# A change to a kernel

A Trainium2 kernel in Tile for eight cores. Each change is traced through the code before it is run; then its result is given, and at the end why.

## The inputs

From the reference program:

~~~python
D_MODEL = 1024
BATCH = 1
SEQ = 512
DEPTH = 1
N_META = 16
EPS = 1e-6
ATT_HEADS = 8
ATT_HEAD_DIM = 64
ATT_WIDTH = ATT_HEADS * ATT_HEAD_DIM
Q_BLOCK = 128
HGRN_HEADS = 8
HGRN_K = 128
HGRN_V = 128
HGRN_KEY_WIDTH = HGRN_HEADS * HGRN_K
HGRN_WIDTH = HGRN_HEADS * HGRN_V
HGRN_CHUNK = 64
N_GROUPS = 4
EXPERTS_PER_GROUP = 8
N_EXPERTS = N_GROUPS * EXPERTS_PER_GROUP
TOP_K = 2
EXPERT_FF = 512
MOE_BLOCK = 128
IN_SIZES = (ATT_WIDTH, ATT_WIDTH, ATT_WIDTH, ATT_HEADS, HGRN_KEY_WIDTH, HGRN_KEY_WIDTH, HGRN_WIDTH, HGRN_WIDTH, D_MODEL, D_MODEL)
IN_WIDTH = sum(IN_SIZES)
kernel_name = 'hybrid_fox_hgrn2_hier_moe_block'
_drawn_inputs = setup_float32
def setup_float32(seed: int = 0) -> dict:
    key = jax.random.key(0)
    ks = jax.random.split(key, 18)
    n = jax.random.normal
    f32 = jnp.float32
    return {
        'x': n(ks[0], (BATCH, SEQ, D_MODEL), f32),
        'meta_tokens': n(ks[1], (N_META, D_MODEL), f32),
        'norm_mix_w': 1.0 + 0.02 * n(ks[2], (DEPTH, D_MODEL), f32),
        'w_in': n(ks[3], (DEPTH, D_MODEL, IN_WIDTH), f32) * D_MODEL ** -0.5,
        'attn_forget_b': 3.0 + 0.5 * n(ks[4], (DEPTH, ATT_HEADS), f32),
        'hgrn_lb_logits': 0.1 * n(ks[5], (DEPTH + 1, HGRN_KEY_WIDTH), f32),
        'hgrn_norm_w': 1.0 + 0.02 * n(ks[6], (DEPTH, HGRN_V), f32),
        'w_attn_out': n(ks[7], (DEPTH, ATT_WIDTH, D_MODEL), f32) * ATT_WIDTH ** -0.5,
        'w_hgrn_out': n(ks[8], (DEPTH, HGRN_WIDTH, D_MODEL), f32) * HGRN_WIDTH ** -0.5,
        'w_o': n(ks[9], (DEPTH, D_MODEL, D_MODEL), f32) * D_MODEL ** -0.5,
        'norm_ffn_w': 1.0 + 0.02 * n(ks[10], (DEPTH, D_MODEL), f32),
        'w_router_group': n(ks[11], (DEPTH, D_MODEL, N_GROUPS), f32) * D_MODEL ** -0.5,
        'b_router_group': 0.01 * n(ks[12], (DEPTH, N_GROUPS), f32),
        'w_router_expert': n(ks[13], (DEPTH, D_MODEL, N_EXPERTS), f32) * D_MODEL ** -0.5,
        'b_router_expert': 0.01 * n(ks[14], (DEPTH, N_EXPERTS), f32),
        'w_expert_in': n(ks[15], (DEPTH, N_EXPERTS, D_MODEL, 2 * EXPERT_FF), f32) * D_MODEL ** -0.5,
        'w_expert_out': n(ks[16], (DEPTH, N_EXPERTS, EXPERT_FF, D_MODEL), f32) * EXPERT_FF ** -0.5,
        'norm_final_w': 1.0 + 0.02 * n(ks[17], (D_MODEL,), f32),
    }
def setup_float32(seed=0):
    import zlib
    import numpy as np
    out = dict(_drawn_inputs(seed))
    spreads = {}
    factors = {'norm_mix_w': 2.969,
     'hgrn_norm_w': 16.431,
     'b_router_group': 26.597,
     'b_router_expert': 27.175,
     'norm_final_w': 8.239,
     'norm_ffn_w': 5.762}
    for name, (base, spread) in spreads.items():
        noise = np.random.default_rng([zlib.crc32(name.encode()), seed]).standard_normal(out[name].shape)
        drawn = base * np.exp(spread * noise) if base else spread * noise
        out[name] = jnp.asarray(drawn.astype(out[name].dtype))
    for name, factor in factors.items():
        out[name] = (out[name] * factor).astype(out[name].dtype)
    return out
def setup_inputs():
    return {k: jnp.asarray(v).astype(jnp.bfloat16) for k, v in setup_float32(0).items()}
~~~

## The kernel

This version passes the check below. Parts that the changes do not touch are left out, as marked.

~~~python
import contextlib
import concourse.bass as bass
import concourse.tile as tile
from concourse import mybir
F32 = mybir.dt.float32
BF = mybir.dt.bfloat16
FH = mybir.dt.float16
FR = mybir.dt.float32r
ALU = mybir.AluOpType
AF = mybir.ActivationFunctionType
AX = mybir.AxisListType
EPS = 1e-6
GROUPS = [list(range(8))]
R8 = ("core_a", "core_b", "hbm")
def input_shard_spec():
    return {}
def kernel(tc, ins, outs):
    nc = tc.nc
    V, S, P, T, Y = nc.vector, nc.scalar, nc.gpsimd, nc.tensor, nc.sync
    out = outs[0]
    with (
        tc.sbuf_pool(name="sb", bufs=1) as sb,
# ... lines 23 to 26 left out
    ):
        pools = [es.enter_context(tc.psum_pool(name="ps", bufs=2))]
        def bank(dt=F32, name="b", tag="t"):
            return pools[-1].tile([128, 512 if dt == F32 else 1024], dt, tag=tag, name=name)
        def st(shape, dt=F32, name=None):
            return sb.tile(shape, dt, name=name)
        K = 1024
        def ot(off, shape, dt, name):
            return ov.tile(shape, dt, name=name, offset=off)
        def tt(name):
            return tp.tile([128, 528], F32, tag="T", name=name)
        S.add_instruction(mybir.InstLoadActFuncSet(name=nc.get_next_instruction_name(), act_func_set_id=6, ins=[], outs=[]))
        pid = nc.partition_id()
# ... lines 40 to 43 left out
        def xload(qd, E=Y):
            cs_ = slice(qd * 256, qd * 256 + 256)
            E.dma_start(out=xt[:, :, cs_], in_=x[0, :, cs_].rearrange("(j p) c -> p j c", p=128))
# ... lines 47 to 49 left out
        S.dma_start(out=rows[0:8, :], in_=ins["norm_mix_w"][0, :].rearrange("(a p) -> a p", a=8))
        xload(3, S)
        S.dma_start(out=xm[:], in_=ins["meta_tokens"][:, :])
        w_in = ins["w_in"]
        wi = ot(48 * K, [128, 8, 961], BF, "wi")
        def wload(dst, base, n):
            Y.dma_start(
                out=wi[:, :, dst : dst + n],
                in_=w_in[0, :, bass.ds(pid * n + base, n)].rearrange("(k p) c -> p k c", p=128),
            )
# ... lines 60 to 62 left out
        Y.dma_start(out=rows[8:16, :], in_=ins["norm_ffn_w"][0, :].rearrange("(a p) -> a p", a=8))
        Y.dma_start(out=rows[16:17, :], in_=ins["hgrn_norm_w"][:, :])
        Y.dma_start(out=rows[17:19, :], in_=ins["hgrn_lb_logits"][:, bass.ds(pid * 128, 128)])
# ... lines 66 to 72 left out
        bfb = st([128, 1], BF, "bfb")
        Y.dma_start(out=bfb[:], in_=ins["attn_forget_b"][0:1, bass.ds(pid, 1)].to_broadcast([128, 1]))
        bff = st([128, 1], F32, "bff")
        P.tensor_copy(out=bff[:], in_=bfb[:])
        xown = st([128, 512], BF, "xown")
        for hf in range(2):
            Y.dma_start(out=xown[hf * 64 : hf * 64 + 64, :], in_=x[0, bass.ds(pid * 64, 64), hf * 512 : hf * 512 + 512])
        wat = ot(0, [128, 8, 1024], BF, "wat")
        for hf in range(2):
            Y.dma_start(out=wat[hf * 64 : hf * 64 + 64, :, :], in_=ins["w_attn_out"][0].rearrange("(h p) c -> p h c", p=64))
        whg = ot(16 * K, [128, 8, 1024], BF, "whg")
        Y.dma_start(out=whg[:], in_=ins["w_hgrn_out"][0].rearrange("(h p) c -> p h c", p=128))
        wo = ot(32 * K, [128, 8, 1024], BF, "wo")
        Y.dma_start(out=wo[:], in_=ins["w_o"][0].rearrange("(h p) c -> p h c", p=128))
        wr = st([128, 8, 36], BF, "wr")
        Y.dma_start(out=wr[:, :, 0:4], in_=ins["w_router_group"][0].rearrange("(k p) c -> p k c", p=128))
        Y.dma_start(out=wr[:, :, 4:36], in_=ins["w_router_expert"][0].rearrange("(k p) c -> p k c", p=128))
        brt = st([128, 36], BF, "brt")
        Y.dma_start(out=brt[:, 0:4], in_=ins["b_router_group"][0:1, :].to_broadcast([128, 4]))
        Y.dma_start(out=brt[:, 4:36], in_=ins["b_router_expert"][0:1, :].to_broadcast([128, 32]))
        wfb = st([128, 512], BF, "wfb")
        wlb = st([128, 512], BF, "wlb")
        nf = ins["norm_final_w"].rearrange("(a c) -> a c", a=1)
        for hf in range(2):
            Y.dma_start(out=wfb[hf * 64 : hf * 64 + 64, :], in_=ins["norm_ffn_w"][0:1, hf * 512 : hf * 512 + 512].to_broadcast([64, 512]))
            Y.dma_start(out=wlb[hf * 64 : hf * 64 + 64, :], in_=nf[0:1, hf * 512 : hf * 512 + 512].to_broadcast([64, 512]))
        we1, we2 = [], []
        def piece(e, i):
            if i < 2:
                Y.dma_start(out=we1[e][:, i * 4 : i * 4 + 4], in_=ins["w_expert_in"][0, bass.ds(pid + 8 * e, 1), i * 512 : i * 512 + 512].rearrange("e (k p) c -> p (e k) c", p=128))
            else:
                Y.dma_start(out=we2[e][:], in_=ins["w_expert_out"][0, bass.ds(pid + 8 * e, 1)].rearrange("e (k p) c -> p (e k) c", p=128))
        def late(parts, gate):
            for e, i in parts:
                t = we2[e] if i == 2 else we1[e]
                a = i * 4 if i < 2 else 0
                P.tensor_copy(out=t[0:1, a, 0:1], in_=gate)
                piece(e, i)
        we1.append(st([128, 8, 1024], BF, "we1_0"))
        we2.append(st([128, 4, 1024], BF, "we2_0"))
        for i in range(3):
            piece(0, i)
        we1.append(st([128, 8, 1024], BF, "we1_1"))
        epsc = st([128, 1], F32, "epsc")
        V.memset(epsc[:], EPS)
        epsk = st([128, 1], F32, "epsk")
        V.memset(epsk[:], EPS / 256)
        mhalf = st([128, 1], F32, "mhalf")
        P.memset(mhalf[:], -0.5)
        zf = st([128, 128], F32, "zf")
        P.memset(zf[:], 0.0)
        identf = st([128, 128], F32, "identf")
        P.affine_select(identf[:], zf[:], pattern=[[-1, 128]], compare_op=ALU.not_equal, fill=1.0, base=0, channel_multiplier=1)
        identb = st([128, 128], BF, "identb")
        P.tensor_copy(out=identb[:], in_=identf[:])
        identh = st([128, 128], FH, "identh")
        P.tensor_copy(out=identh[:], in_=identf[:])
        negm = st([128, 128], BF, "negm")
        P.affine_select(negm[:], zf[:], pattern=[[-1, 128]], compare_op=ALU.is_ge, fill=-1e30, base=0, channel_multiplier=1)
        of = st([128, 128], F32, "of")
        P.memset(of[:], 1.0)
        hmask = st([128, 64], F32, "hmask")
        for hf in range(2):
            sl = slice(hf * 64, hf * 64 + 64)
            P.affine_select(hmask[sl, :], of[sl, 0:64], pattern=[[1, 64]], compare_op=ALU.is_ge, fill=0.0, base=0, channel_multiplier=-1)
        oneh16 = st([128, 128], FH, "oneh16")
        P.memset(oneh16[:], 1.0)
        trone = st([128, 512], FH, "trone")
        P.memset(trone[:], 1.0)
        P.affine_select(trone[:, 0:128], of[:], pattern=[[1, 128]], compare_op=ALU.is_ge, fill=0.0, base=0, channel_multiplier=-1)
        tneg = st([16, 16], FH, "tneg")
        P.tensor_scalar(tneg[:], trone[0:16, 0:16], -1.0, None, ALU.add)
        smask = st([128, 528], BF, "smask")
        P.memset(smask[:], 1.0)
# ... lines 147 to 150 left out
        for hf in range(2):
# ... lines 152 to 155 left out
        for hf in range(2):
# ... lines 157 to 165 left out
        def B(i, dt=F32, name="b"):
            return pools[-1].tile([128, 512 if dt == F32 else 1024], dt, tag=f"B{i}", name=name, bufs=1)
# ... lines 168 to 173 left out
        qa = st([97, 512], FR, "qa")
# ... lines 175 to 177 left out
        zfa = st([128, 5], F32, "zfa")
# ... lines 179 to 191 left out
        HP = (hh, hl)
        def mm2(dst, lhs, rhs, u0=0, u1=16, last=16, **kw):
            for u in range(u0, min(u1, last)):
                i, k = u // 8, u % 8
                T.matmul(dst, lhs(k, i), rhs(k, i), start=(u == 0), stop=(u == last - 1), **kw)
        def wcol(c0, n=128):
            return lambda k, i: wi[:, k, c0 : c0 + n]
        def hcol(c0, n):
            return lambda k, i: HP[i][:, k, c0 : c0 + n]
        def trans(k):
            pt = B((3, 4, 6, 7, 2)[k % 5], BF, "pt")
            ks = slice(k * 128, k * 128 + 128)
            for j in range(4):
                T.transpose(pt[:, j * 128 : j * 128 + 128], xt[:, j, ks], identb[:])
            S.activation(hh[:, k, 0:512], pt[:, 0:512], AF.Copy, scale=cols[:, k : k + 1])
            V.scalar_tensor_tensor(hl[:, k, 0:512], pt[:, 0:512], cols[:, k : k + 1], hh[:, k, 0:512], ALU.mult, ALU.subtract)
        rst = st([128, 5], F32, "rst")
        pmx = B(5, BF, "pmx")
        def proj(i, c0, name, last=16):
            b = B(i, F32, name)
            def part(u0, u1):
                mm2(b[:], wcol(c0), hcol(0, 512), u0, u1, last, skip_group_check=True)
            return b, part
        def kstep(k):
            mm2(fh[:], wcol(128), hcol(0, 512), k, k + 1, skip_group_check=True)
# ... lines 217 to 231 left out
        qk, qk_part = proj(1, 0, "qk", 8)
# ... lines 233 to 242 left out
        V.tensor_tensor(out=xms[:], in0=pmx[:, 0:128].rearrange("p (k c) -> p k c", k=8), in1=cols[:, 0:8].unsqueeze(2).to_broadcast([128, 8, 16]), op=ALU.mult)
        V.tensor_copy(out=hh[:, :, 512:528], in_=xms[:])
        V.tensor_copy(out=cols[:, 8:19], in_=pmx[:, 264:275])
        V.tensor_tensor(out=hl[:, :, 512:528], in0=xms[:], in1=hh[:, :, 512:528], op=ALU.subtract)
        S.activation(rst[:], ss[:], AF.Ln, scale=1.0 / (1024 * 256), bias=epsk[:])
        S.activation(rst[:], rst[:], AF.Exp, scale=-0.5)
        rbc = st([128, 528], F32, "rbc")
        rsh = st([128, 5], FH, "rsh")
        rsl = st([128, 5], FH, "rsl")
        V.tensor_copy(out=rsh[:], in_=rst[:])
        V.tensor_tensor(out=rsl[:], in0=rst[:], in1=rsh[:], op=ALU.subtract)
# ... lines 254 to 260 left out
        V.tensor_tensor(out=dl[:], in0=cols[:, 18:19], in1=cols[:, 17:18], op=ALU.subtract)
# ... lines 262 to 267 left out
        P.tensor_tensor(out=wrp[:], in0=wr[:], in1=cols[:, 8:16].unsqueeze(2).to_broadcast([128, 8, 36]), op=ALU.mult)
# ... lines 269 to 272 left out
        def pv(j):
            n = 128 if j < 4 else 16
            b = pvb[j] = B(vbank[j], F32, f"pv{j}")
            mm2(b[0:n, 0:193], hcol(j * 128, n), wcol(384, 193), 0, 8, skip_group_check=True)
            mm2(b[0:n, 64:193], hcol(j * 128, n), wcol(448, 129), 8, 16, skip_group_check=True)
# ... lines 278 to 288 left out
        def pv_ev(j):
            n = 128 if j < 4 else 16
            b = pvb[j]
            S.activation(vv[0:n, j], b[0:n, 0:64], AF.Copy, scale=rst[0:n, j : j + 1])
            S.activation(vi[0:n, j], b[0:n, 64:192], AF.Copy, scale=rst[0:n, j : j + 1])
        def fa_ev(j):
            n = 128 if j < 4 else 16
            V.tensor_scalar(zfa[0:n, j : j + 1], pvb[j][0:n, 192:193], rst[0:n, j : j + 1], bff[0:n], ALU.mult, ALU.add)
        zfh = tt("zfh")
        V.tensor_tensor(out=zfh[:, 0:512], in0=fh[:], in1=rbc[:, 0:512], op=ALU.mult)
        V.tensor_tensor(out=zfh[:, 512:528], in0=pmt[:, 0:16], in1=rbc[:, 512:528], op=ALU.mult)
        sg = tt("sg")
        S.activation(sg[:], zfh[:], AF.Exp, scale=-1.0)
        pvt = B(3, F32, "pvt")
        for a, n in ((0, 128), (128, 65)):
            mm2(pvt[0:n, a : a + 16], wcol(384 + a, n), hcol(512, 16))
        f4 = ot(85 * K, [128, 2, 16], F32, "f4")
        S.copy(f4[:, 0], pvt[:, 0:16])
        S.copy(f4[0:65, 1], pvt[0:65, 128:144])
        pv(2)
        pvb[4] = B(vbank[4], F32, "pv4")
# ... lines 310 to 313 left out
        qh, qh_part = proj(0, 256, "qh")
        V.tensor_scalar(sg[:], sg[:], 1e18, 1.0, ALU.min, ALU.add)
        S.activation(sg[:], sg[:], AF.Ln)
        S.activation(sg[:], sg[:], AF.Exp, scale=-1.0)
        lf = tt("lf")
        S.activation(lf[:], sg[:], AF.Ln, scale=lbc[:, 1:2], bias=lbc[:, 0:1])
        kh = tt("kh")
        V.tensor_scalar(kh[:], sg[:], lbc[:, 2:3], lbc[:, 1:2], ALU.mult, ALU.add)
        bb = tt("bb")
        V.tensor_tensor_scan(bb[:], smask[:], lf[:], 0.0, ALU.mult, ALU.add)
        for j in (4, 1, 2, 3, 0):
            pv_ev(j)
        db = tt("db")
        bv = bb[:, 0:512].rearrange("p (n c) -> p n c", c=64)
        V.tensor_tensor(out=db[:, 0:512].rearrange("p (n c) -> p n c", c=64), in0=bv, in1=bv[:, :, 31:32].to_broadcast([128, 8, 64]), op=ALU.subtract)
        V.tensor_tensor(out=db[:, 512:528], in0=bb[:, 512:528], in1=bb[:, 519:520].to_broadcast([128, 16]), op=ALU.subtract)
        V.tensor_scalar(db[:], db[:], 80.0, -80.0, ALU.min, ALU.max)
        for j in (4, 1, 2, 3, 0):
            fa_ev(j)
        V.tensor_tensor(out=qa[0:64, :], in0=qk[0:64, :], in1=rbc[0:64, 0:512], op=ALU.mult)
        ki = tt("ki")
        S.activation(ki[:], db[:], AF.Exp, scale=-1.0)
        e1 = tt("e1")[:, 0:512]
        S.activation(e1[:], db[:, 0:512], AF.Exp)
        V.tensor_copy(out=cs[:, 0, 0:8], in_=bv[:, :, 31])
        V.tensor_copy(out=cs[:, 0, 8:9], in_=bb[:, 519:520])
        V.tensor_copy(out=cs[:, 1, 0:8], in_=bv[:, :, 63])
        V.tensor_copy(out=cs[:, 1, 8:9], in_=bb[:, 527:528])
        V.tensor_tensor(out=cs[:, 1], in0=cs[:, 1], in1=cs[:, 0], op=ALU.subtract)
        V.tensor_tensor(out=ki[:], in0=ki[:], in1=kh[:], op=ALU.mult)
        V.tensor_tensor(out=cs[:, 2, 0:7], in0=cs[:, 1, 0:7], in1=cs[:, 0, 1:8], op=ALU.add)
        V.tensor_tensor(out=cs[:, 2, 8:9], in0=cs[:, 1, 8:9], in1=cs[:, 0, 0:1], op=ALU.add)
        S.activation(cs[:, 2, :], cs[:, 2, :], AF.Exp)
        la = st([128, 5], F32, "la")
        lah = st([128, 5], FH, "lah")
        ab = st([128, 5], F32, "ab")
        V.tensor_tensor(out=ka[0:64, 0:512], in0=qk[64:128, :], in1=rbc[64:128, 0:512], op=ALU.mult)
        V.tensor_tensor(out=ka[0:64, 512:528], in0=pmt[64:128, 16:32], in1=rbc[64:128, 512:528], op=ALU.mult)
        V.scalar_tensor_tensor(ab[:], zfa[:], -1.0, zfa[:], ALU.mult, ALU.max)
        S.activation(ab[:], ab[:], AF.Exp, scale=-1.0)
        S.activation(ab[:], ab[:], AF.Ln, bias=1.0)
        V.scalar_tensor_tensor(la[:], zfa[:], 0.0, ab[:], ALU.min, ALU.subtract)
        V.tensor_scalar(lah[:], la[:], -8.0, 60000.0, ALU.mult, ALU.min)
        V.scalar_tensor_tensor(e1[:], rbc[:, 0:512], 128.0 ** -0.5, e1[:], ALU.mult, ALU.mult)
        qh_part(0, 16)
        pg, g_part = proj(6, 577, "pg")
        kit = ot(85 * K, [128, 5, 128], F32, "kit")
        pk = B(3, F32, "pk")
        for j in range(4):
            T.transpose(pk[:, j * 128 : j * 128 + 128], ki[:, j * 128 : j * 128 + 128], identf[:])
        pkm = B(4, F32, "pkm")
        T.transpose(pkm[0:16, 0:128], ki[:, 512:528], identf[:])
        S.copy(kit[0:16, 4], pkm[0:16, 0:128])
        S.copy(kit[:, 0:4], pk[:].rearrange("p (j c) -> p j c", j=4))
        g_part(0, 4)
        prow = B(1, F32, "prow")
        prw2 = B(5, F32, "prw2")
        T.matmul(prw2[64:65, 0:16], lah[0:16, 4:5], tneg[:], start=True, stop=True)
        for j in range(4):
            T.matmul(prow[64:65, j * 128 :], lah[:, j : j + 1], trone[:, 0 : 512 - j * 128], start=(j == 0), stop=(j == 3), skip_group_check=True)
        qi = tt("qi")[:, 0:512]
        V.tensor_tensor(out=qi[:], in0=qh[:], in1=e1[:], op=ALU.mult)
        S.copy(ka[64:65, 512:528], prw2[64:65, 0:16])
        S.copy(ka[64:65, 0:512], prow[64:65, :])
        V.tensor_tensor(out=ka[96:97, 512:528], in0=prw2[64:65, 0:16], in1=ka[64:65, 512:528], op=ALU.subtract)
        V.tensor_tensor(out=ka[96:97, 0:512], in0=prow[64:65, :], in1=ka[64:65, 0:512], op=ALU.subtract)
        st_sc = ot(92 * K, [128, 8, 128], F32, "st_sc")
        uu = ot(96 * K, [128, 7, 128], F32, "uu")
        pm = B(4, F32, "pm")
        T.matmul(pm[:, 0:128], kit[0:16, 4], vi[0:16, 4], start=True, stop=True)
        S.activation(st_sc[:, 0], pm[:, 0:128], AF.Copy, scale=cs[:, 2, 8:9])
        pkv = [B(7, F32, "pkv0"), B(2, F32, "pkv1")]
        for j in range(4):
# ... lines 387 to 392 left out
        def state(n):
            pv_ = pkv[n % 2][:, (n // 2) * 128 : (n // 2) * 128 + 128]
            if n == 0:
                V.tensor_tensor(out=uu[:, 0], in0=st_sc[:, 0], in1=pv_, op=ALU.add)
            else:
                V.scalar_tensor_tensor(uu[:, n], uu[:, n - 1], cs[:, 2, n - 1 : n], pv_, ALU.mult, ALU.add)
            S.activation(st_sc[:, n + 1], uu[:, n], AF.Copy, scale=cs[:, 2, n : n + 1])
        def scmask():
            for hf in range(2):
                sl = slice(hf * 64, hf * 64 + 64)
                V.tensor_tensor(out=sc[sl, :, hf, :], in0=psc[sl, 0:256].rearrange("p (j c) -> p j c", j=4), in1=hmask[sl, :].unsqueeze(1).to_broadcast([64, 4, 64]), op=ALU.mult)
        send = st([128, 8, 3, 64], BF, "send")
# ... lines 405 to 408 left out
        A = {}
        def a_scores(i):
            w = 128 * (i + 1)
            qs_ = qa[:, i * 128 : i * 128 + 128]
            b = B(sbank[i], F32, f"sco{i}")
            bm = b[:, w : w + 16] if i < 3 else B(5, F32, "scm")[:, 0:16]
            T.matmul(b[:, 0:w], qs_, ka[:, 0:w], start=True, stop=False)
            T.matmul(b[:, w - 128 : w], identb[:], negm[:], start=False, stop=True)
            T.matmul(bm, qs_, ka[:, 512:528], start=True, stop=True)
            A[i] = dict(b=b, bm=bm, w=w)
        def a_max(i):
            a = A[i]
            mx = a["mx"] = st([128, 1], F32, f"mx{i}")
            if i < 3:
                V.tensor_reduce(mx[:], a["b"][:, 0 : a["w"] + 16], AX.X, ALU.max)
                V.tensor_scalar(mx[:], mx[:], -0.125, None, ALU.mult)
            else:
                mm = st([128, 1], F32, "mm")
                V.tensor_reduce(mm[:], a["bm"], AX.X, ALU.max)
                V.tensor_reduce(mx[:], a["b"][:], AX.X, ALU.max)
                V.tensor_scalar(mx[:], mx[:], mm[:], -0.125, ALU.max, ALU.mult)
        def a_exp(i):
            a = A[i]
            b, bm, w, mx = a["b"], a["bm"], a["w"], a["mx"]
            sm = a["sm"] = st([128, 2], F32, f"sm{i}")
            pp = a["pp"] = tp.tile([128, 528], FH, tag="pp", name=f"pp{i}", bufs=4)
            if i < 3:
                S.activation(pp[:, 0 : w + 16], b[:, 0 : w + 16], AF.Exp, scale=0.125, bias=mx[:], accum_out=sm[:, 0:1])
            else:
                S.activation(pp[:, 0:w], b[:, 0:w], AF.Exp, scale=0.125, bias=mx[:], accum_out=sm[:, 0:1])
                S.activation(pp[:, w : w + 16], bm, AF.Exp, scale=0.125, bias=mx[:], accum_out=sm[:, 1:2])
        def a_norm(i):
            a = A[i]
            w, sm, pp = a["w"], a["sm"], a["pp"]
            rs = st([128, 1], F32, f"rs{i}")
            if i < 3:
                V.reciprocal(rs[:], sm[:, 0:1])
            else:
                V.tensor_tensor(out=rs[:], in0=sm[:, 0:1], in1=sm[:, 1:2], op=ALU.add)
                V.reciprocal(rs[:], rs[:])
            V.tensor_scalar(pp[:, 0 : w + 16], pp[:, 0 : w + 16], rs[:], None, ALU.mult)
        def a_trans(i):
            a = A[i]
            w, pp = a["w"], a["pp"]
            ptp = B(pbank[i], FH, f"ptp{i}")
            for j in range(i + 1):
                T.transpose(ptp[:, j * 128 : j * 128 + 128], pp[:, j * 128 : j * 128 + 128], identh[:])
            T.transpose(ptp[0:16, 512:640], pp[:, w : w + 16], identh[:])
            pT = a["pT"] = tp.tile([128, 5, 128], FH, tag="pT", name=f"pT{i}", bufs=2)
            V.tensor_copy(out=pT[:, 0 : i + 1], in_=ptp[:, 0:w].rearrange("p (j c) -> p j c", c=128))
            S.copy(pT[0:16, 4], ptp[0:16, 512:640])
        def a_out(i):
            pT = A[i]["pT"]
            poa = A[i]["po"] = B(obank[i], F32, f"poa{i}")
            for j in range(i + 1):
                T.matmul(poa[0:64, 0:128], vv[:, j], pT[:, j], start=(j == 0), stop=False)
            T.matmul(poa[0:64, 0:128], vv[0:16, 4], pT[0:16, 4], start=False, stop=True)
        def a_send(i):
            pav = A[i]["po"][0:64, 0:128].rearrange("p (s c) -> p s c", c=64)
            S.copy(send[0:64, 2 * i : 2 * i + 2, 2, :], pav)
            V.tensor_tensor(out=send[64:128, 2 * i : 2 * i + 2, 2, :], in0=pav, in1=send[0:64, 2 * i : 2 * i + 2, 2, :], op=ALU.subtract)
        psc = B(5, F32, "psc")
        for n in range(8):
            hf = n % 2
            T.matmul(psc[hf * 64 : hf * 64 + 64, (n // 2) * 64 : (n // 2) * 64 + 64], ki[:, n * 64 : n * 64 + 64], qi[:, n * 64 : n * 64 + 64], start=True, stop=True)
        state(0)
        state(1)
        g_part(4, 8)
        a_scores(0)
        a_scores(1)
        scmask()
        a_max(0)
        a_exp(0)
        state(2)
        state(3)
        a_scores(2)
        a_max(1)
# ... lines 486 to 490 left out
        a_norm(0)
        g_part(8, 16)
        a_max(2)
        a_exp(2)
        po = B(2, F32, "po")
        def hgrn_out(js):
            for j in js:
                T.matmul(po[:, j * 128 : j * 128 + 128], vi[:, j], sc[:, j].rearrange("p a c -> p (a c)"), start=True, stop=False)
                for hf in range(2):
                    n = 2 * j + hf
                    T.matmul(po[:, n * 64 : n * 64 + 64], st_sc[:, n], qi[:, n * 64 : n * 64 + 64], start=False, stop=(hf == 1))
# ... lines 502 to 509 left out
        V.tensor_tensor(out=gz[:], in0=pg[:], in1=rbc[:, 0:512], op=ALU.mult)
# ... lines 511 to 515 left out
        S.activation(osq[:], po[:], AF.Square)
        V.tensor_scalar(gz[:], gz[:], 1e18, 1.0, ALU.min, ALU.add)
        S.activation(gz[:], gz[:], AF.Ln)
        S.activation(gz[:], gz[:], AF.Exp, scale=-1.0)
        a_trans(2)
        a_out(1)
# ... lines 522 to 526 left out
        ors = tt("ors")[:, 0:512]
        S.activation(ors[:], pms[:], AF.Ln, bias=epsc[:])
        S.activation(ors[:], ors[:], AF.Exp, scale=-0.5)
        og = tt("og")[:, 0:512]
        V.scalar_tensor_tensor(og[:], po[:], cols[:, 16:17], gz[:], ALU.mult, ALU.mult)
# ... lines 532 to 535 left out
        V.tensor_tensor(out=og[:], in0=og[:], in1=ors[:], op=ALU.mult)
        ohv = og[:].rearrange("p (s c) -> p s c", c=64)
        S.copy(send[:, :, 0, :], ohv)
        a_out(3)
        a_send(2)
        V.tensor_tensor(out=send[:, :, 1, :], in0=ohv, in1=send[:, :, 0, :], op=ALU.subtract)
        a_send(3)
        with tc.collective(replica_groups=GROUPS, shared_outs=[recv[:]], sems=1) as cc:
            (r,) = cc.sems
            inc = cc.remote_dma_broadcast_einops(recv[:], send[:], remote_sem=r, rearrange="R p S a f -> S p R a f")
            tc.no_sync_barrier()
            late([(1, 0)], send[0:1, 0, 0, 0:1])
            cc.wait_inc(r, inc, acquire=[recv[:]])
        we2.append(ot(96 * K, [128, 4, 1024], BF, "we2_1"))
        for e in range(2, 4):
            o = (48 + 24 * (e - 2)) * K
            we1.append(ot(o, [128, 8, 1024], BF, f"we1_{e}"))
            we2.append(ot(o + 16 * K, [128, 4, 1024], BF, f"we2_{e}"))
        ga_part(6, 8)
        gb, gb_part = proj(2, 833, "gb")
        gb_part(0, 16)
        gsend = ot(81 * K, [128, 8, 2, 64], F32, "gsend")
        grecv = st([128, 8, 2, 64], F32, "grecv")
        for gi, b in ((0, ga), (1, gb)):
            gt = tt(f"gt{gi}")[:, 0:512]
            V.tensor_tensor(out=gt[:], in0=b[:], in1=rbc[:, 0:512], op=ALU.mult)
            S.activation(gt[:], gt[:], AF.Tanh, scale=0.5)
            V.tensor_scalar(gsend[:, :, gi, :], gt[:].rearrange("p (s c) -> p s c", c=64), 0.5, 0.5, ALU.mult, ALU.add)
        with tc.collective(replica_groups=GROUPS, shared_outs=[grecv[:]], sems=1) as cc:
            (r,) = cc.sems
            inc = cc.remote_dma_broadcast_einops(grecv[:], gsend[:], remote_sem=r, rearrange="R p S a f -> S p R a f")
            tc.no_sync_barrier()
            late([(1, 1), (2, 0), (2, 1)], gsend[0:1, 0, 0, 0:1])
            cc.wait_inc(r, inc, acquire=[grecv[:]])
        es.close()
        pools.append(es2.enter_context(tc.psum_pool(name="ps2", bufs=4, reuse_waits="tile")))
        es2.enter_context(tc.manual_schedule(engines={mybir.EngineType.PE, mybir.EngineType.DVE}))
        def X(dt=F32, name="x"):
            return bank(dt, name, "x")
        def Z(dt=F32, name="z"):
            return bank(dt, name, "z")
        mixh = st([128, 8, 64], BF, "mixh")
        mixl = st([128, 8, 64], BF, "mixl")
        for q in range(2):
# ... lines 580 to 597 left out
            V.tensor_tensor(out=t1[:], in0=t1[:], in1=t2[:], op=ALU.add)
            S.copy(mixh[:, qs], t1[:])
            if q == 0:
                P.tensor_tensor(out=mixl[:, qs], in0=t1[:], in1=mixh[:, qs], op=ALU.subtract)
            else:
                V.tensor_tensor(out=mixl[:, qs], in0=t1[:], in1=mixh[:, qs], op=ALU.subtract)
        ph = Z(F32, "ph")
        for q in range(2):
            for i, mx_ in enumerate((mixh, mixl)):
                for k in range(q * 4, q * 4 + 4):
                    for hf in range(2):
                        T.matmul(ph[hf * 64 : hf * 64 + 64, :], mx_[:, k], wo[:, k, hf * 512 : hf * 512 + 512], start=(k == 0 and i == 0), stop=(k == 7 and i == 1), skip_group_check=True)
        hm = st([128, 512], F32, "hm")
        sqm = tt("sqm")[:, 0:512]
# ... lines 612 to 619 left out
                T.transpose(pht[:, q * 128 : q * 128 + 128], hm[:, q * 128 : q * 128 + 128], identf[:])
        pqm = Z(F32, "pqm")
        for c in range(2):
            T.matmul(pqm[:, 0:1], pair[:].rearrange("p a b -> p (a b)"), ssm[:, c : c + 1], start=(c == 0), stop=(c == 1))
        hmT = tt("hmT")[:, 0:512].rearrange("p (q c) -> p q c", q=8)
        S.copy(hmT[:], pht[:].rearrange("p (q c) -> p q c", q=8))
        V.tensor_scalar(r2[:], pqm[:, 0:1], EPS, None, ALU.add)
        P.tensor_tensor(out=r2[:], in0=r2[:], in1=mhalf[:], op=ALU.pow)
        vo = [st([128, 256], BF, f"vo{c}") for c in range(2)]
        for c in range(2):
            cs_ = slice(c * 256, c * 256 + 256)
            V.scalar_tensor_tensor(vo[c][:], hm[:, cs_], r2[:], wfb[:, cs_], ALU.mult, ALU.mult)
        ev = [ot(c * 4 * K, [128, 8, 256], BF, f"ev{c}") for c in range(2)]
        eg = st([128, 8, 32], BF, "eg")
        pl = Z(F32, "pl")
        for k in range(8):
            for dup in range(2):
                T.matmul(pl[dup * 64 : dup * 64 + 64, 0:36], hmT[:, (k % 4) * 2 + k // 4], wrp[:, k, :], start=(k == 0), stop=(k == 7), skip_group_check=True)
        lg = st([128, 36], F32, "lg")
        V.scalar_tensor_tensor(lg[:], pl[:, 0:36], r2[:], brt[:], ALU.mult, ALU.add)
        gm = st([128, 8], F32, "gm")
        V.tensor_reduce(gm[:, 0:1], lg[:, 0:4], AX.X, ALU.max)
        gk = st([128, 4], F32, "gk")
        V.tensor_scalar(gk[:], lg[:, 0:4], gm[:, 0:1], -1e30, ALU.is_lt, ALU.mult)
        es = st([128, 4, 8], F32, "es")
        V.tensor_tensor(out=es[:], in0=lg[:, 4:36].rearrange("p (g e) -> p g e", g=4), in1=gk[:].unsqueeze(2).to_broadcast([128, 4, 8]), op=ALU.add)
        esf = es[:].rearrange("p g e -> p (g e)")
        t8 = st([128, 8], F32, "t8")
        V.max(t8[:], esf)
        mo = st([128, 32], BF, "mo")
        V.tensor_scalar(mo[:], esf, t8[:, 1:2], None, ALU.is_ge)
        V.tensor_scalar(gm[:, 1:2], gm[:, 0:1], -1.0, None, ALU.mult)
        with tc.collective(replica_groups=GROUPS, shared_outs=[ev[0][:], ev[1][:], eg[:]], sems=3) as cc:
            q = cc.sems
            order = ((ev[0], vo[0]), (eg, mo), (ev[1], vo[1]))
            incs = [cc.remote_dma_broadcast_einops(d[:], a[:], remote_sem=q[i], repeat="R p f -> S p R f") for i, (d, a) in enumerate(order)]
            tc.no_sync_barrier()
            late([(3, 0), (3, 1), (1, 2), (2, 2), (3, 2)], vo[1][0:1, 0:1])
            for i, (d, _) in enumerate(order):
                cc.wait_inc(q[i], incs[i], acquire=[d[:]])
        trf = tri[:].rearrange("p a b -> p (a b)")
        mr = st([128, 8], BF, "mr")
        with nc.allow_low_precision("counts of at most 4"):
            V.tensor_reduce(mr[:], mo[:].rearrange("p (g j) -> p j g", g=4), AX.X, ALU.add)
        keep = Z(F32, "keep")
        for i in range(16):
            T.matmul(keep[:, 0:256], vo[0][:, 0:128], vo[0][:], start=True, stop=True)
        eg4 = eg[:].rearrange("p r (g j) -> p r g j", g=4)
        mk = st([128, 8, 4], BF, "mk")
        V.tensor_copy(out=mk[:].unsqueeze(3), in_=eg4[:, :, :, bass.ds(pid, 1)])
        pp_ = Z(F32, "ppos")
        T.matmul(pp_[:, 0:32], trf, mk[:].rearrange("p r e -> p (r e)"), start=True, stop=False)
# ... lines 672 to 674 left out
        pos = st([128, 32], F32, "pos")
        def dispatch(oneh, xg, po3, hook=None):
            for rr in range(8):
                V.tensor_tensor(
# ... lines 679 to 690 left out
            for dd in range(2):
                for half in range(2):
                    kk = half * 4 + dd * 2
                    (S.copy if half else V.tensor_copy)(xg[:, kk : kk + 2].rearrange("p a c -> p (a c)"), bx[half][dd][:])
        def slots(oneh, oT, gs, go):
            pgs = Z(F32, "pgs")
            pb = [Z(BF, f"pb{pr_}") for pr_ in range(2)]
            for pr_ in range(2):
                for rr in range(8):
                    for hf in range(2):
                        T.matmul(pgs[hf * 64 : hf * 64 + 64, pr_ * 4 : pr_ * 4 + 4], oneh[0:64, rr, :, pr_ * 2 + hf], go[0:64, rr], start=(rr == 0), stop=(rr == 7), skip_group_check=True)
            for pr_ in range(2):
                for rr in range(8):
                    for hf in range(2):
                        T.transpose(pb[pr_][hf * 64 : hf * 64 + 64, rr * 64 : rr * 64 + 64], oneh[0:64, rr, :, pr_ * 2 + hf], identb[0:64, 0:64])
            for pr_ in range(2):
                for hf in range(2):
                    sl = slice(hf * 64, hf * 64 + 64)
                    V.tensor_scalar(gs[sl, pr_ : pr_ + 1], pgs[sl, pr_ * 4 + pr_ * 2 + hf : pr_ * 4 + pr_ * 2 + hf + 1], 0.5, None, ALU.mult)
            for pr_ in range(2):
                (V.tensor_copy if pr_ else S.copy)(oT[:, pr_].rearrange("p r c -> p (r c)"), pb[pr_][:, 0:512])
        def ffn_in(xg, acts, hook=None):
            bh = [X(F32, f"bh{e}") for e in range(4)]
            for e in range(4):
                if e == 2 and hook:
                    hook()
                for m_ in range(8):
                    for k in (0, 4, 1, 5, 2, 6, 3, 7):
                        T.matmul(bh[e][:, m_ * 64 : m_ * 64 + 64], we1[e][:, k, m_ * 128 : m_ * 128 + 128], xg[:, k, e:256:4], start=(k == 0), stop=(k == 7))
            for e in range(4):
                sl_ = tt(f"sl{e}")[:, 0:256]
                S.activation(sl_[:], bh[e][:, 0:256], AF.Tanh, scale=0.5)
                V.scalar_tensor_tensor(sl_[:], sl_[:], 1.0, bh[e][:, 0:256], ALU.add, ALU.mult)
                V.tensor_tensor(out=acts[:, e].rearrange("p a c -> p (a c)"), in0=sl_[:], in1=bh[e][:, 256:512], op=ALU.mult)
        def ffn_mid(acts):
            by = [[X(F32, f"by{pr_}{c}") for c in range(2)] for pr_ in range(2)]
            for pr_ in range(2):
                for c in range(2):
                    for h in range(2):
                        for k in range(4):
                            for hf in range(2):
                                T.matmul(by[pr_][c][hf * 64 : hf * 64 + 64, h * 256 : h * 256 + 256], acts[:, pr_ * 2 + hf, k], we2[pr_ * 2 + hf][:, k, h * 512 + c * 256 : h * 512 + c * 256 + 256], start=(k == 0), stop=(k == 3), skip_group_check=True)
            return by
        def ffn_out(acts, gs, ys, oT, sink):
            by = ffn_mid(acts)
            for pr_ in range(2):
                V.tensor_scalar(ys[:, 0, pr_], by[pr_][0][:], gs[:, pr_ : pr_ + 1], None, ALU.mult)
                S.activation(ys[:, 1, pr_], by[pr_][1][:], AF.Copy, scale=gs[:, pr_ : pr_ + 1])
            for c in range(2):
                bc = [Z(F32, f"bc{c}{r2_}") for r2_ in range(4)]
                for rr in range(8):
                    i = rr % 2
                    for pr_ in range(2):
                        for half in range(2):
                            T.matmul(bc[rr // 2][half * 64 : half * 64 + 64, i * 256 : i * 256 + 256], oT[:, pr_, rr], ys[:, c, pr_, half * 256 : half * 256 + 256], start=(pr_ == 0), stop=(pr_ == 1), skip_group_check=True)
                for r2_ in range(4):
                    rs_ = slice(r2_ * 2, r2_ * 2 + 2)
                    dst = sink[c][:, rs_].rearrange("p a c -> p (a c)")
                    V.tensor_tensor(out=dst, in0=bc[r2_][:], in1=dst, op=ALU.add)
        def finish(parts, pat, gather, fall, rall, fin, nm):
            sqf = tt(nm + "sqf")[:, 0:512]
            s1f = st([128, 2], F32, nm + "s1f")
            r3 = st([128, 1], F32, nm + "r3")
            pf = [X(F32, f"{nm}pf{i}") for i in range(4)]
            fo = [ot(8 * K + 512 * i, [128, 256], BF, f"{nm}fo{i}") for i in range(4)]
            n = len(parts)
            def resid(i):
                c, h = i // 2, i % 2
                T.matmul(pf[i][h * 64 : h * 64 + 64, 0:256], identf[:, h * 64 : h * 64 + 64], hm[:, c * 256 : c * 256 + 256], start=True, stop=False, skip_group_check=True)
            with tc.collective(replica_groups=GROUPS, shared_outs=[a[:] for a, _ in parts] + [fall[:], rall[:]], sems=n + 1) as cc:
                q = cc.sems
                kw = {"sizes": {"q": 16}} if "q" in pat else {}
                incs = [cc.remote_dma_broadcast_einops(dst[:], src[:], remote_sem=q[i], rearrange=pat, **kw) for i, (dst, src) in enumerate(parts)]
                for i in range(2):
                    cc.wait_inc(q[i], incs[i], acquire=[parts[i][0][:]])
                inc = 0
                for i in range(4):
# ... lines 768 to 776 left out
                    if i + 2 < n:
                        cc.wait_inc(q[i + 2], incs[i + 2], acquire=[parts[i + 2][0][:]])
                pq = Z(F32, nm + "pqf")
                for c in range(2):
# ... lines 781 to 794 left out
        gs = st([128, 2], F32, "gs")
# ... lines 796 to 827 left out
        for pr_ in range(2):
# ... lines 829 to 840 left out
        prb = st([128, 8], BF, "prb")
        V.tensor_scalar(prb[:], prp[:, 0:8], 1000.0, None, ALU.add)
        hr = ot(20 * K, [128, 2, 8, 16], BF, "hr")
        for m_ in range(2):
# ... lines 845 to 854 left out
        def gathering():
            pR = Z(BF, "pR")
            for m_ in range(2):
                T.transpose(pR[:, m_ * 64 : m_ * 64 + 64], hr[0:64, m_].rearrange("p j q -> p (j q)"), identb[0:64, 0:64])
            S.copy(Rg[:].rearrange("p a c -> p (a c)"), pR[:, 0:128])
        def counts():
            pcn = Z(F32, "pcn")
            T.matmul(pcn[0:1, 0:256], onea[:, 0:1], eg[:].rearrange("p r e -> p (r e)"), start=True, stop=True)
            V.tensor_reduce(cnt[:, 0:32], pcn[0:1, 0:256].rearrange("p (r e) -> p e r", e=32), AX.X, ALU.add)
            V.tensor_reduce(cnt[:, 32:96].rearrange("p (r j) -> p r j", j=8), pcn[0:1, 0:256].rearrange("p (r g j) -> p r j g", g=4, j=8), AX.X, ALU.add)
            V.tensor_reduce(cnt[:, 96:97], cnt[:, 0:32], AX.X, ALU.max)
            V.tensor_reduce(cnt[:, 97:98], cnt[:, 32:96], AX.X, ALU.max)
            V.tensor_copy(out=cnti[:, 0:1], in_=cnt[:, 96:97])
            V.tensor_scalar(cnti[:, 1:2], cnt[:, 97:98], 2.0, cnt[:, 96:97], ALU.mult, ALU.max)
        acts = ot(18 * K, [128, 4, 4, 64], BF, "acts")
        ffn_in(xg, acts, gathering)
        tc.no_sync_barrier()
        S.add_instruction(mybir.InstLoadActFuncSet(name=nc.get_next_instruction_name(), act_func_set_id=6, ins=[], outs=[]))
        ys = ot(20 * K, [128, 2, 2, 512], BF, "ys")
        by = ffn_mid(acts)
        for pr_ in range(2):
            V.tensor_copy(out=ys[:, 0, pr_], in_=by[pr_][0][:])
            S.copy(ys[:, 1, pr_], by[pr_][1][:])
        snd = [ot((24 + i) * K, [128, 2, 256], BF, f"snd{i}") for i in range(4)]
        rec = [ot((28 + i) * K, [128, 2, 256], BF, f"rec{i}") for i in range(4)]
        for i in range(4):
            c, h = i // 2, i % 2
            bp = Z(F32, f"bp{i}")
            for m_ in range(2):
                for pr_ in range(2):
                    T.matmul(bp[:, m_ * 256 : m_ * 256 + 256], Pm[:, pr_, m_], ys[:, c, pr_, h * 256 : h * 256 + 256], start=(pr_ == 0), stop=(pr_ == 1), skip_group_check=True)
            (S.copy if i % 2 else V.tensor_copy)(snd[i][:].rearrange("p a c -> p (a c)"), bp[:])
        fall = ot(40 * K, [128, 8, 512], BF, "fall")
        rall = st([128, 8, 1], F32, "rall")
        fin = ot(10 * K, [128, 8, 512], BF, "fin")
        def gather(i, dst):
            for m_ in range(2):
                T.matmul(dst, Rg[:, m_], rec[i][:, m_], start=False, stop=(m_ == 1), skip_group_check=True)
        finish(list(zip(rec, snd)), "R (S q) m f -> S (R q) m f", gather, fall, rall, fin, "")
        nmax = nc.values_load(cnti[:, 0:1], min_val=0, max_val=512)
        over = nc.values_load(cnti[:, 1:2], min_val=0, max_val=1024)
        with tc.If(over > 64):
# ... lines 897 to 908 left out
            go = st([128, 8, 4], BF, "go")
            V.tensor_copy(out=go[:].unsqueeze(3), in_=egx[:].rearrange("p r (g j) -> p r g j", g=4)[:, :, :, bass.ds(pid, 1)])
            V.tensor_copy(out=pos[:], in_=po3[:])
            pox = st([128, 32], BF, "pox")
            with tc.For_i(0, nmax, 64):
                V.tensor_copy(out=pox[:], in_=pos[:])
                dispatch(onehx, xgx, pox)
                slots(onehx, oTx, gs, go)
                ffn_in(xgx, actx)
                ffn_out(actx, gs, ysx, oTx, partx)
                V.tensor_scalar(pos[:], pos[:], -64.0, None, ALU.add)
            precx = [ot((32 + 4 * c) * K, [128, 8, 256], BF, f"precx{c}") for c in range(2)]
            fallx = ot(40 * K, [128, 8, 512], BF, "fallx")
            finx = ot(10 * K, [128, 8, 512], BF, "finx")
            def gatherx(i, dst):
                h = i % 2
                for rr in range(8):
                    T.matmul(dst, identb[:, h * 64 : h * 64 + 64], precx[i // 2][:, rr], start=False, stop=(rr == 7), skip_group_check=True)
            finish(list(zip(precx, partx)), "R p S f -> S p R f", gatherx, fallx, rall, finx, "x")
~~~

## The check

Each version is built for the chip and then run in the instruction-level simulator with its race detector on. The run must end, and the outputs must be finite and agree with the reference within bounds. A version can fail by a data race, a semaphore race, a deadlock, NaN or inf, wrong values, a read of memory that it has not written, or a refusal by the build. The simulator fills memory that was never written with NaN and refuses most reads of bytes that still belong to an earlier tile. Tile gives a tile its slot at its first write; tiles of one tag take their slots in the order in which the code first writes them, while other ready work may be reordered; a deadlock over slots is found when the kernel is built.

## Change 1, to the kernel above

~~~diff
--- before.py
+++ after.py
@@ -97,22 +97,21 @@
             Y.dma_start(out=wfb[hf * 64 : hf * 64 + 64, :], in_=ins["norm_ffn_w"][0:1, hf * 512 : hf * 512 + 512].to_broadcast([64, 512]))
             Y.dma_start(out=wlb[hf * 64 : hf * 64 + 64, :], in_=nf[0:1, hf * 512 : hf * 512 + 512].to_broadcast([64, 512]))
         we1, we2 = [], []
-        def piece(e, i):
-            if i < 2:
-                Y.dma_start(out=we1[e][:, i * 4 : i * 4 + 4], in_=ins["w_expert_in"][0, bass.ds(pid + 8 * e, 1), i * 512 : i * 512 + 512].rearrange("e (k p) c -> p (e k) c", p=128))
-            else:
-                Y.dma_start(out=we2[e][:], in_=ins["w_expert_out"][0, bass.ds(pid + 8 * e, 1)].rearrange("e (k p) c -> p (e k) c", p=128))
+        def piece(e, a, b, o=0):
+            w, t = (("w_expert_in", we1), ("w_expert_out", we2))[o]
+            Y.dma_start(out=t[e][:, a:b], in_=ins[w][0, bass.ds(pid + 8 * e, 1), a * 128 : b * 128].rearrange("e (k p) c -> p (e k) c", p=128))
         def late(parts, gate):
-            for e, i in parts:
-                t = we2[e] if i == 2 else we1[e]
-                a = i * 4 if i < 2 else 0
-                P.tensor_copy(out=t[0:1, a, 0:1], in_=gate)
-                piece(e, i)
+            for p_ in parts:
+                t = (we2 if len(p_) > 3 else we1)[p_[0]]
+                P.tensor_copy(out=t[0:1, p_[1], 0:1], in_=gate)
+                piece(*p_)
         we1.append(st([128, 8, 1024], BF, "we1_0"))
         we2.append(st([128, 4, 1024], BF, "we2_0"))
-        for i in range(3):
-            piece(0, i)
+        piece(0, 0, 4)
+        piece(0, 4, 8)
+        piece(0, 0, 4, 1)
         we1.append(st([128, 8, 1024], BF, "we1_1"))
+        piece(1, 0, 1)
         epsc = st([128, 1], F32, "epsc")
         V.memset(epsc[:], EPS)
         epsk = st([128, 1], F32, "epsk")
@@ -330,30 +329,30 @@
         V.tensor_scalar(db[:], db[:], 80.0, -80.0, ALU.min, ALU.max)
         for j in (4, 1, 2, 3, 0):
             fa_ev(j)
-        V.tensor_tensor(out=qa[0:64, :], in0=qk[0:64, :], in1=rbc[0:64, 0:512], op=ALU.mult)
         ki = tt("ki")
         S.activation(ki[:], db[:], AF.Exp, scale=-1.0)
         e1 = tt("e1")[:, 0:512]
         S.activation(e1[:], db[:, 0:512], AF.Exp)
+        V.tensor_tensor(out=ki[:], in0=ki[:], in1=kh[:], op=ALU.mult)
+        la = st([128, 5], F32, "la")
+        lah = st([128, 5], FH, "lah")
+        ab = st([128, 5], F32, "ab")
+        V.scalar_tensor_tensor(ab[:], zfa[:], -1.0, zfa[:], ALU.mult, ALU.max)
+        S.activation(ab[:], ab[:], AF.Exp, scale=-1.0)
+        S.activation(ab[:], ab[:], AF.Ln, bias=1.0)
         V.tensor_copy(out=cs[:, 0, 0:8], in_=bv[:, :, 31])
         V.tensor_copy(out=cs[:, 0, 8:9], in_=bb[:, 519:520])
         V.tensor_copy(out=cs[:, 1, 0:8], in_=bv[:, :, 63])
         V.tensor_copy(out=cs[:, 1, 8:9], in_=bb[:, 527:528])
         V.tensor_tensor(out=cs[:, 1], in0=cs[:, 1], in1=cs[:, 0], op=ALU.subtract)
-        V.tensor_tensor(out=ki[:], in0=ki[:], in1=kh[:], op=ALU.mult)
         V.tensor_tensor(out=cs[:, 2, 0:7], in0=cs[:, 1, 0:7], in1=cs[:, 0, 1:8], op=ALU.add)
         V.tensor_tensor(out=cs[:, 2, 8:9], in0=cs[:, 1, 8:9], in1=cs[:, 0, 0:1], op=ALU.add)
         S.activation(cs[:, 2, :], cs[:, 2, :], AF.Exp)
-        la = st([128, 5], F32, "la")
-        lah = st([128, 5], FH, "lah")
-        ab = st([128, 5], F32, "ab")
+        V.scalar_tensor_tensor(la[:], zfa[:], 0.0, ab[:], ALU.min, ALU.subtract)
+        V.tensor_scalar(lah[:], la[:], -8.0, 60000.0, ALU.mult, ALU.min)
+        V.tensor_tensor(out=qa[0:64, :], in0=qk[0:64, :], in1=rbc[0:64, 0:512], op=ALU.mult)
         V.tensor_tensor(out=ka[0:64, 0:512], in0=qk[64:128, :], in1=rbc[64:128, 0:512], op=ALU.mult)
         V.tensor_tensor(out=ka[0:64, 512:528], in0=pmt[64:128, 16:32], in1=rbc[64:128, 512:528], op=ALU.mult)
-        V.scalar_tensor_tensor(ab[:], zfa[:], -1.0, zfa[:], ALU.mult, ALU.max)
-        S.activation(ab[:], ab[:], AF.Exp, scale=-1.0)
-        S.activation(ab[:], ab[:], AF.Ln, bias=1.0)
-        V.scalar_tensor_tensor(la[:], zfa[:], 0.0, ab[:], ALU.min, ALU.subtract)
-        V.tensor_scalar(lah[:], la[:], -8.0, 60000.0, ALU.mult, ALU.min)
         V.scalar_tensor_tensor(e1[:], rbc[:, 0:512], 128.0 ** -0.5, e1[:], ALU.mult, ALU.mult)
         qh_part(0, 16)
         pg, g_part = proj(6, 577, "pg")
@@ -365,7 +364,7 @@
         T.transpose(pkm[0:16, 0:128], ki[:, 512:528], identf[:])
         S.copy(kit[0:16, 4], pkm[0:16, 0:128])
         S.copy(kit[:, 0:4], pk[:].rearrange("p (j c) -> p j c", j=4))
-        g_part(0, 4)
+        g_part(0, 6)
         prow = B(1, F32, "prow")
         prw2 = B(5, F32, "prw2")
         T.matmul(prw2[64:65, 0:16], lah[0:16, 4:5], tneg[:], start=True, stop=True)
@@ -473,7 +472,7 @@
             T.matmul(psc[hf * 64 : hf * 64 + 64, (n // 2) * 64 : (n // 2) * 64 + 64], ki[:, n * 64 : n * 64 + 64], qi[:, n * 64 : n * 64 + 64], start=True, stop=True)
         state(0)
         state(1)
-        g_part(4, 8)
+        g_part(6, 8)
         a_scores(0)
         a_scores(1)
         scmask()
@@ -544,7 +543,7 @@
             (r,) = cc.sems
             inc = cc.remote_dma_broadcast_einops(recv[:], send[:], remote_sem=r, rearrange="R p S a f -> S p R a f")
             tc.no_sync_barrier()
-            late([(1, 0)], send[0:1, 0, 0, 0:1])
+            late([(1, 1, 5)], send[0:1, 0, 0, 0:1])
             cc.wait_inc(r, inc, acquire=[recv[:]])
         we2.append(ot(96 * K, [128, 4, 1024], BF, "we2_1"))
         for e in range(2, 4):
@@ -565,7 +564,7 @@
             (r,) = cc.sems
             inc = cc.remote_dma_broadcast_einops(grecv[:], gsend[:], remote_sem=r, rearrange="R p S a f -> S p R a f")
             tc.no_sync_barrier()
-            late([(1, 1), (2, 0), (2, 1)], gsend[0:1, 0, 0, 0:1])
+            late([(1, 5, 8), (2, 0, 4), (2, 4, 8), (1, 0, 1, 1)], gsend[0:1, 0, 0, 0:1])
             cc.wait_inc(r, inc, acquire=[grecv[:]])
         es.close()
         pools.append(es2.enter_context(tc.psum_pool(name="ps2", bufs=4, reuse_waits="tile")))
@@ -626,9 +625,10 @@
         V.tensor_scalar(r2[:], pqm[:, 0:1], EPS, None, ALU.add)
         P.tensor_tensor(out=r2[:], in0=r2[:], in1=mhalf[:], op=ALU.pow)
         vo = [st([128, 256], BF, f"vo{c}") for c in range(2)]
-        for c in range(2):
+        def vout(c):
             cs_ = slice(c * 256, c * 256 + 256)
             V.scalar_tensor_tensor(vo[c][:], hm[:, cs_], r2[:], wfb[:, cs_], ALU.mult, ALU.mult)
+        vout(0)
         ev = [ot(c * 4 * K, [128, 8, 256], BF, f"ev{c}") for c in range(2)]
         eg = st([128, 8, 32], BF, "eg")
         pl = Z(F32, "pl")
@@ -648,13 +648,14 @@
         V.max(t8[:], esf)
         mo = st([128, 32], BF, "mo")
         V.tensor_scalar(mo[:], esf, t8[:, 1:2], None, ALU.is_ge)
+        vout(1)
         V.tensor_scalar(gm[:, 1:2], gm[:, 0:1], -1.0, None, ALU.mult)
         with tc.collective(replica_groups=GROUPS, shared_outs=[ev[0][:], ev[1][:], eg[:]], sems=3) as cc:
             q = cc.sems
             order = ((ev[0], vo[0]), (eg, mo), (ev[1], vo[1]))
             incs = [cc.remote_dma_broadcast_einops(d[:], a[:], remote_sem=q[i], repeat="R p f -> S p R f") for i, (d, a) in enumerate(order)]
             tc.no_sync_barrier()
-            late([(3, 0), (3, 1), (1, 2), (2, 2), (3, 2)], vo[1][0:1, 0:1])
+            late([(3, 0, 4), (3, 4, 8), (1, 1, 4, 1), (2, 0, 4, 1), (3, 0, 4, 1)], vo[1][0:1, 0:1])
             for i, (d, _) in enumerate(order):
                 cc.wait_inc(q[i], incs[i], acquire=[d[:]])
         trf = tri[:].rearrange("p a b -> p (a b)")
@@ -722,18 +723,16 @@
                 S.activation(sl_[:], bh[e][:, 0:256], AF.Tanh, scale=0.5)
                 V.scalar_tensor_tensor(sl_[:], sl_[:], 1.0, bh[e][:, 0:256], ALU.add, ALU.mult)
                 V.tensor_tensor(out=acts[:, e].rearrange("p a c -> p (a c)"), in0=sl_[:], in1=bh[e][:, 256:512], op=ALU.mult)
-        def ffn_mid(acts):
+        def ffn_mid(by, acts, pr_, c):
+            for h in range(2):
+                for k in range(4):
+                    for hf in range(2):
+                        T.matmul(by[pr_][c][hf * 64 : hf * 64 + 64, h * 256 : h * 256 + 256], acts[:, pr_ * 2 + hf, k], we2[pr_ * 2 + hf][:, k, h * 512 + c * 256 : h * 512 + c * 256 + 256], start=(k == 0), stop=(k == 3), skip_group_check=True)
+        def ffn_out(acts, gs, ys, oT, sink):
             by = [[X(F32, f"by{pr_}{c}") for c in range(2)] for pr_ in range(2)]
             for pr_ in range(2):
                 for c in range(2):
-                    for h in range(2):
-                        for k in range(4):
-                            for hf in range(2):
-                                T.matmul(by[pr_][c][hf * 64 : hf * 64 + 64, h * 256 : h * 256 + 256], acts[:, pr_ * 2 + hf, k], we2[pr_ * 2 + hf][:, k, h * 512 + c * 256 : h * 512 + c * 256 + 256], start=(k == 0), stop=(k == 3), skip_group_check=True)
-            return by
-        def ffn_out(acts, gs, ys, oT, sink):
-            by = ffn_mid(acts)
-            for pr_ in range(2):
+                    ffn_mid(by, acts, pr_, c)
                 V.tensor_scalar(ys[:, 0, pr_], by[pr_][0][:], gs[:, pr_ : pr_ + 1], None, ALU.mult)
                 S.activation(ys[:, 1, pr_], by[pr_][1][:], AF.Copy, scale=gs[:, pr_ : pr_ + 1])
             for c in range(2):
@@ -871,19 +870,27 @@
         tc.no_sync_barrier()
         S.add_instruction(mybir.InstLoadActFuncSet(name=nc.get_next_instruction_name(), act_func_set_id=6, ins=[], outs=[]))
         ys = ot(20 * K, [128, 2, 2, 512], BF, "ys")
-        by = ffn_mid(acts)
-        for pr_ in range(2):
-            V.tensor_copy(out=ys[:, 0, pr_], in_=by[pr_][0][:])
-            S.copy(ys[:, 1, pr_], by[pr_][1][:])
+        by = [[X(F32, f"by{pr_}{c}") for c in range(2)] for pr_ in range(2)]
         snd = [ot((24 + i) * K, [128, 2, 256], BF, f"snd{i}") for i in range(4)]
         rec = [ot((28 + i) * K, [128, 2, 256], BF, f"rec{i}") for i in range(4)]
-        for i in range(4):
+        def mid(pr_, c):
+            ffn_mid(by, acts, pr_, c)
+            (S.copy if pr_ else V.tensor_copy)(ys[:, c, pr_], by[pr_][c][:])
+        def permute(i):
             c, h = i // 2, i % 2
             bp = Z(F32, f"bp{i}")
             for m_ in range(2):
                 for pr_ in range(2):
                     T.matmul(bp[:, m_ * 256 : m_ * 256 + 256], Pm[:, pr_, m_], ys[:, c, pr_, h * 256 : h * 256 + 256], start=(pr_ == 0), stop=(pr_ == 1), skip_group_check=True)
             (S.copy if i % 2 else V.tensor_copy)(snd[i][:].rearrange("p a c -> p (a c)"), bp[:])
+        mid(0, 0)
+        mid(1, 0)
+        mid(0, 1)
+        permute(0)
+        permute(1)
+        mid(1, 1)
+        permute(2)
+        permute(3)
         fall = ot(40 * K, [128, 8, 512], BF, "fall")
         rall = st([128, 8, 1], F32, "rall")
         fin = ot(10 * K, [128, 8, 512], BF, "fin")
~~~

### Trace

1. Hunks in order.
 - `piece(e, a, b, o=0)` and `late`: DMA slices into `we1`/`we2`, and the gate cell written by `P.tensor_copy`.
 - Early loads: `piece(0, …)` three times, plus a new `piece(1, 0, 1)` into `we1_1` row 0.
 - HGRN and forget-gate block: order of the `ki`, `ab`, `cs`, `la`, `lah`, `qa` and `ka` instructions.
 - `g_part(0, 6)` and `g_part(6, 8)`: PSUM tag B6.
 - First and second `late` lists: `we1_1`, `we1_2`, and now `we2_1` row 0 in the second window.
 - `vout(0)`, then `vout(1)` after `mo`: tiles `vo0` and `vo1`.
 - Third `late` list: `we1_3` and the rest of `we2`.
 - `ffn_mid(by, acts, pr_, c)` and `ffn_out`: tag x.
 - `mid`/`permute`: tags x and z, `ys`, `snd`.

2. Addresses of `piece`. `ins[w][0, …, a * 128 : b * 128]` goes to `t[e][:, a:b]`. For (0,0,4) that is rows 0..511 to k 0..3; for (0,4,8) rows 512..1023 to k 4..7. With o=1, (0,0,4,1) is all 512 rows of `w_expert_out` to k 0..3. These equal the old i=0, 1, 2. For (1,0,1) k is 1: source `p (e k) c` is [128,1,1024] and destination `[:, 0:1]` is [128,1,1024]. For (1,1,4,1), rows 128..511 go to k 1..3. The shapes agree.

3. Is every weight row filled before `ffn_in` and `ffn_mid` read it?
 - `we1_1`: 0..0 early, 1..4 in the first window, 5..7 in the second.
 - `we1_2`: 0..3 and 4..7 in the second. `we1_3`: 0..3 and 4..7 in the third.
 - `we2_1`: 0 in the second, 1..3 in the third. `we2_2` and `we2_3`: 0..3 in the third.
 - No row is missing or loaded twice. `len(p_) > 3` selects `we2` exactly for the four-tuples.

4. Does a gate cell survive as data? `P.tensor_copy(out=t[0:1, p_[1], 0:1], in_=gate)` writes row a, column 0, and `piece(*p_)` then overwrites rows a..b-1 including that cell. For (1,1,5) the cell is row 1, so the row 0 loaded early is not disturbed. The same-tile overlap gives the DMA a wait on the copy. The operands are SBUF only, so GpSimd may execute it.

5. `piece(1, 0, 1)` comes before any gate. `we1_1` is an `st` tile with its own name, hence its own tag in a `bufs=1` pool; taking its slot earlier adds no tag. `we1.append(...)` stands on the line above, so the list index exists. No fault.

6. Overlays for the moved `we2_1` write. `we2_1` is at 96 K, 4·1024·2 = 8 KiB, so 96..104 K. Printed tiles there: `uu` at 96 K, 7·128·4 = 3.5 KiB. Its last readers are the `state(n)` calls, which feed `st_sc` and `hgrn_out`, ahead of `send`. `gsend` spans 81..85 K, `kit` 85..87.5 K and `st_sc` 92..96 K: all outside. Could a tile still read after the second window sit in 96..104 K? `recv` is such a tile, and its allocation line is among those left out; nothing printed places it there. This remains the least visible point, and no printed line shows a conflict.

7. `we1_2` at 48..64 K over `wi` (8·961·2 = 15376 bytes from 48 K): the last printed reader is `gb_part(0, 16)`, before the gate from `gsend`. `we1_3` at 72..88 K covers `gsend`, but it stays in the third window. Both are as before.

8. The reordered vector block.
 - `ki` times `kh` now follows both exponentials; `ki` was written by `S.activation(ki[:], db[:], …)`.
 - `ab` reads `zfa`, whose five columns `fa_ev` writes earlier, and `la` comes after `S.activation(ab[:], ab[:], AF.Ln, bias=1.0)`.
 - `la`, `lah` and `ab` are allocated above their first use.
 - `cs` keeps its chain: copies, subtract, two adds, Exp.

 Could the engines wait in a circle? ScalarE takes ki Exp, e1 Exp, ab Exp, ab Ln, cs Exp. VectorE takes ki multiply, ab, cs work, la. Each wait points to an earlier item on the other list, so no circle forms.

9. Does the later `qa` read lose its bank? `qk` is tag B1; `qa` reads partitions 0..63 and `ka` reads 64..127. The next B1 tile is `prow`, first written after both in program order, so its slot waits for those reads. `qa[0:64]` is first needed in `a_scores(0)`, much later. For tag T, `ki`, `e1` and `qi` keep their order of first write; the later reads of `bb` take no data from any of them. Closed.

10. `g_part`: the units on `pg` were 0..3, 4..7, 8..15 and are now 0..5, 6..7, 8..15. `start` holds only at u=0 and `stop` only at u=15. All sixteen products enter once, and other groups in between use other B tags. The Trainium skill's PSUM page says `first_mm` clears only its own bank and quadrants, so `pg` keeps its sum.

11. `vout`. `vo[1]` is written after `mo` and before `order` is sent and before the gate `vo[1][0:1, 0:1]`. `hm`, `r2` and `wfb` are not rebound or rewritten in the printed lines between the calls. `keep` reads only `vo[0]`. VectorE is under `manual_schedule` here; `vout(1)` waits for nothing that a later VectorE instruction produces.

12. `ffn_out`: the inner `for c` fills by[pr_][0] and by[pr_][1], then the two scalings read them. First writes run 00, 01, 10, 11, as before.

13. The main path, PE order: mid00, mid10, mid01, permute0, permute1, mid11, permute2, permute3. `by` is created 00, 01, 10, 11 but first written 00, 10, 01, 11. Does that upset tag x with 4 slots? A slot is taken at first write, so the four take the slots that `bh0..3` leave once `acts` is written. Each `bh` reader precedes them and needs no `by`. Four slots suffice even if all four were live at once.

14. `ys` before its readers: permute0 and permute1 read `ys[:, 0, 0]` (mid00, VectorE) and `ys[:, 0, 1]` (mid10, ScalarE). permute2 and permute3 read `ys[:, 1, 0]` (mid01) and `ys[:, 1, 1]` (mid11). All are written first. The index `ys[:, c, pr_]` with `by[pr_][c]` matches the old `ys[:, 0, pr_]` and `ys[:, 1, pr_]`. VectorE and ScalarE may both read PSUM.

15. Groups within a `by` bank: h=0 finishes k=3 for both 64-partition halves before h=1 starts, and the halves lie in different quadrants. In `bp`, m_=0 ends at pr_=1 before m_=1 starts. Bit clearing harms no open sum.

16. The interleaving writes `snd0` and `snd1` (24..26 K) while `acts` (18..20 K) is still read by mid11 and `ys` (20..24 K) still receives c=1. The ranges are disjoint. VectorE order ys00, ys10, snd0, snd2 follows PE order; the ScalarE copies depend only on matmuls already queued. `bp` uses tag z in the same order 0..3. No circle.

17. `finish` is partly left out, but its arguments, `rec`/`snd` pairs and semaphore count are unchanged; `pf` takes x slots after the `ys` copies free them.

18. Weighing: no fault follows from the printed lines. The riskiest new access is the second-window write to `we2_1` row 0 over the old `uu`; `state`'s last read, which precedes `send`, closes it, apart from what hidden tiles may occupy 96..104 K. The next is the new `by` order, closed by slot assignment at first write. The forecast is a pass.

Verdict before the run: it passes the check (chance of passing: 85 in 100).

### Result

The version passed the check.

## Why change 1 passed

A near version deadlocked:

~~~text
concourse.bass_interp.DeadlockException: Deadlock detected!
Tile we1_3_842 (needed by I-883, InstTensorCopy from kernel.py::109) is waiting for a slot of tag 'offset=73728 bytes=16384 bufs=1 align_bytes=32' of pool 'ov' (bufs=1); live tiles on the bytes of that tag's free slots: gsend_863.
If tiles on the same bytes must be live at the same time, give one of them other bytes, for example with offset= or a larger ring window.
Core 0, ins I-884, InstDMACopy from kernel.py::103 deadlocked waiting for instruction I-883, InstTensorCopy from kernel.py::109 to complete in instruction I-884
[cut]
~~~

From that version to this one (the hunks that bear on the fault; 2 others are left out):

~~~diff
--- before.py
+++ after.py
@@ -567,5 +565,5 @@
             inc = cc.remote_dma_broadcast_einops(grecv[:], gsend[:], remote_sem=r, rearrange="R p S a f -> S p R a f")
             tc.no_sync_barrier()
-            late([(1, (5, 8)), (2, (0, 4)), (2, (4, 8)), (3, (0, 1))], gsend[0:1, 0, 0, 0:1])
+            late([(1, 5, 8), (2, 0, 4), (2, 4, 8), (1, 0, 1, 1)], gsend[0:1, 0, 0, 0:1])
             cc.wait_inc(r, inc, acquire=[grecv[:]])
         es.close()
@@ -658,5 +656,5 @@
             incs = [cc.remote_dma_broadcast_einops(d[:], a[:], remote_sem=q[i], repeat="R p f -> S p R f") for i, (d, a) in enumerate(order)]
             tc.no_sync_barrier()
-            late([(3, (1, 4)), (3, (4, 8)), (1, None), (2, None), (3, None)], vo[1][0:1, 0:1])
+            late([(3, 0, 4), (3, 4, 8), (1, 1, 4, 1), (2, 0, 4, 1), (3, 0, 4, 1)], vo[1][0:1, 0:1])
             for i, (d, _) in enumerate(order):
                 cc.wait_inc(q[i], incs[i], acquire=[d[:]])
~~~

The change could most easily break where a `late` gate copy is the first write of a weight tile laid over the gate's own source. `late` runs `P.tensor_copy(out=t[0:1, p_[1], 0:1], in_=gate)`, and a tile takes its slot at its first write. `gsend` is `ot(81 * K, [128, 8, 2, 64], F32, ...)`: 4 KiB, 81..85 K. `we1_3` is 16 KiB at 72 K, so 72..88 K, over all of it.

The near version put `(3, (0, 1))` in the list gated by `gsend[0:1, 0, 0, 0:1]`. That copy needs `gsend` live as its input and `gsend` released for its output's slot, a circle on every schedule. The message names it: I-883, the copy, waits for `we1_3_842`'s slot at `offset=73728 bytes=16384`, with `gsend_863` live; I-884, the DMA, waits for I-883. No program results.

The passing list ends in `(1, 0, 1, 1)`. Its tile `we2_1` lies at 96..104 K, clear of `gsend`. `we1_3` is first written in the third window, as `(3, 0, 4)` gated by `vo[1][0:1, 0:1]`, an `st` tile, so `gsend` can be released first. The kernel before the change was protected likewise: its `(3, 0)` stood under the `vo[1]` gate.

The deciding rule is slot assignment at first write, with release only after all accessors; the slot wait itself is in the message.

On a chip. No chip run of this version is shown, and a pass in the simulator leaves that open.

The trace in hindsight. The forecast was right. Steps 6 and 7 decided it: step 6 places `gsend` at 81..85 K, outside `we2_1`'s 96..104 K, and step 7 sees that `we1_3` at 72..88 K covers `gsend` but "stays in the third window". It did not spell out that a gate copy needs both tiles at once, which makes that placement a deadlock test. Steps 6 and 17 rested partly on left-out lines: the bytes of `recv` and the body of `finish`. The pass settles, for the simulator, step 6's doubt about hidden tiles in 96..104 K, and the changed first-write order of `by` in step 13.

To carry over. When a gated prefetch is moved to an earlier window, compare the byte range of each tile the gate copy writes first with that of the gate's source: if they overlap, the copy waits for the release of its own input.
